# A change to a kernel

A Trainium2 kernel in Tile. Each change is traced through the code before it is run; then its result is given, and at the end why.

## The inputs

From the reference program:

~~~python
D_MODEL = 1024
BATCH = 1
SEQ = 512
DEPTH = 1
DEC_BATCH = 8
DEC_SEQ = 8
PAST_LEN = 4096
PAGE_SIZE = 128
P_DIM = 256
H_A = 4
DH_A = 64
E_A = 2 * DH_A
H_R = 4
K_R = 128
V_R = 128
HGRN_CHUNK = 32
Q_BLOCK = 128
N_GROUPS = 4
EXPERTS_PER_GROUP = 4
N_EXPERTS = N_GROUPS * EXPERTS_PER_GROUP
TOP_K = 2
D_EXPERT = 256
ROPE_THETA = 10000.0
EPS = 1e-6
NEG_INF = -1e30
ATT_WIDTH = H_A * E_A
REC_WIDTH = H_R * V_R
IN_WIDTHS = (2 * H_A * DH_A, 2 * H_A * DH_A, H_A * E_A, H_R * K_R, H_R * K_R, H_R * V_R, H_R * V_R, D_MODEL, D_MODEL)
D_IN = sum(IN_WIDTHS)
kernel_name = 'diffattn_hgrn2_hmoe_hybrid_step'
~~~

## The kernel

This version passes the check below. Parts that the changes do not touch are left out, as marked.

~~~python
from collections import defaultdict
from contextlib import ExitStack
import numpy as np
import concourse.bass as bass
import concourse.tile as tile
from concourse import mybir
F32 = mybir.dt.float32
F32R = mybir.dt.float32r
BF = mybir.dt.bfloat16
I32 = mybir.dt.int32
AF = mybir.ActivationFunctionType
ALU = mybir.AluOpType
AX = mybir.AxisListType
PSUM = bass.MemoryType.PSUM
D = 1024
SEQ = 512
NB = 8
T = 8
NT = SEQ + NB * T
HALF = NT // 2
# ... lines 21 to 23 left out
H = 4
# ... lines 25 to 29 left out
NE = 16
DE = 256
MAXOV = 8
# ... lines 33 to 85 left out
CAPS = {"F": 21, "G": 2}
NMR = 12
# ... lines 88 to 113 left out
    for tl in range(NE):
        r += [wkey(tl) + (0,), wkey(tl) + (1,)] + ([wkey(tl - 1) + (2,)] if tl else [])
    return r + [wkey(NE - 1) + (2,)] + [wkey(NE) + (c,) for c in range(3)] + [("pg", c) for c in range(4)]
MORDER = _morder()
class Event:
    def __init__(self):
        self.t = None
class Lane:
    def __init__(self, gen, prio, t=0.0):
        self.gen, self.prio, self.t, self.wait, self.done, self.eng = gen, prio, t, None, Event(), None
# ... lines 124 to 162 left out
class Kern:
    def __init__(self, tc, a, o):
# ... lines 165 to 168 left out
        nc.raw = r
        self.dma = Engine(self, None, None)
        nc.tensor = self.pe = Engine(self, r.tensor, _cost_pe)
        nc.vector = Engine(self, r.vector, _cost_dve)
        nc.scalar = Engine(self, r.scalar, _cost_act)
# ... lines 174 to 180 stand in the diff
        self.lanes.append(l)
        return l.done
    def run_lanes(self, until=None):
        while self.lanes if until is None else any(e.t is None for e in until):
            ok = [l for l in self.lanes if self.can(l)]
            if not ok:
                raise RuntimeError(f"lanes stuck: {[(l.gen.__name__, l.wait) for l in self.lanes]} {self.used}")
            now = [l for l in ok if l.t <= self.pe.clk]
            if now:
                l = min(now, key=lambda x: x.prio)
            else:
                l = min(ok, key=lambda x: x.t)
                self.pe.clk = l.t
            self.lane = l
            try:
                w = next(l.gen)
                l.wait = w
            except StopIteration:
                l.done.t = l.t
                self.lanes.remove(l)
            self.lane = None
    def can(self, l):
        w = l.wait
        if w is None:
            return True
        if isinstance(w, Event):
            if w.t is None:
                return False
            l.t = max(l.t, w.t)
            l.wait = None
            return True
        return self.used[w[0]] + (w[1]() if callable(w[1]) else w[1]) <= self.cap[w[0]]
    def set(self, ev):
        ev.t = self.lane.t
    def free(self, tag, n=1):
        self.used[tag] -= n
        assert self.used[tag] >= 0
    def take(self, tag):
        self.used[tag] += 1
        assert self.used[tag] <= self.cap[tag], tag
# ... lines 221 to 232 stand in the diff
        self.n += 1
        return pool.tile(list(shape), dt, name=f"{tag}_{self.n}", tag=tag)
    def small(self, shape, dt=F32, tag="sm"):
        self.n += 1
        w = int(np.prod(shape[1:]))
        return self.pS.tile(list(shape), dt, name=f"{tag}_{self.n}", tag=f"{tag}{w}", bufs=8 if tag == "sm" and w <= 16 else 4 if tag == "oh" else 1 if tag in ("al", "w", "wx", "d") else 2)
# ... lines 239 to 241 left out
    def aside(self, f):
        t, eng = self.lane.t, self.lane.eng
        f()
        e, self.lane.t, self.lane.eng = self.lane.t + 0.2, t, eng
        return e
    def split(self, hi, lo, src):
        self.nc.scalar.copy(hi, src)
        self.nc.vector.tensor_tensor(lo, src, hi.bitcast(F32), op=ALU.subtract)
    def rstd(self, ss, n, shape):
        nc = self.nc
        self.n += 1
        w = int(np.prod(shape[1:]))
        x, ti, y, tm = (self.pS.tile(list(shape), d, name=f"{t}_{self.n}", tag=f"{t}{w}", bufs=4)
# ... lines 255 to 260 left out
        for _ in range(3):
# ... lines 262 to 291 left out
    def setup_rest(self):
# ... lines 293 to 306 left out
        one = self.small([128, 1])
# ... lines 308 to 414 left out
    def issue_w(self, j):
        i, c = j // 2, slice(j % 2 * 512, j % 2 * 512 + 512)
        raw = self.tl("raw", [128, 512])
# ... lines 418 to 431 left out
    def lane_wsplit(self):
        for i in range(60):
            yield self.wrev[2 * i]
            kind, j = CHUNKS[i]
            if kind != "out" or j not in (4, 5):
                yield ("hi", 1)
                yield ("lo", 1)
                hi, lo = self.tl("hi", [128, 1024], F32R), self.tl("lo", [128, 1024], F32R)
            else:
                yield self.midev
                yield ("Hy", 2)
                hi, lo = self.tl("Hy", [128, 1024], F32R), self.tl("Hy", [128, 1024], F32R)
            self.wsp.append((hi, lo))
            for c in range(2):
                yield self.wrev[2 * i + c]
                sl = slice(c * 512, c * 512 + 512)
# ... lines 448 to 450 left out
    def in_proj(self, i):
        nc = self.nc
        sl = [slice(0, HALF), slice(HALF, NT)]
        c = CH_AT["in", i]
        yield self.wev[2 * c]
        hi, lo = (x.rearrange("p (k c) -> p k c", k=8) for x in self.wsp[c])
# ... lines 457 to 503 left out
    def lane_main(self):
        for i in range(44):
            yield from self.in_proj(i)
        self.free("H", 8)
        self.set(self.inev)
        yield from self.branches()
        yield from self.out_second()
    def lane_gates(self):
        yield self.gatego
        for b in (1, 0):
            for m in range(8):
                yield ("F", 4 if self.midev.t is None else 1 + 2 * (1 - b))
                g = self.f()
                i = IN_AT["gg" if b else "ga", m]
                yield self.gsev[i]
                self.gev[b, m].t = self.aside(lambda: self.nc.gpsimd.dma_start(g, self.g_d[i]))
                self.gt[b, m] = g
# ... lines 521 to 542 left out
    def lane_qkv(self):
# ... lines 544 to 549 left out
        rp = self.t(self.pR, [128, 256], F32, "pgt")
# ... lines 551 to 588 left out
    def lane_attn(self):
# ... lines 590 to 596 left out
        for h in range(4):
            yield self.hev[h]
            for qb in range(4):
# ... lines 600 to 609 left out
                for c in range(2):
# ... lines 611 to 613 left out
                    nc.vector.reduce_max(mx, s[:, :n], axis=AX.X)
# ... lines 615 to 623 left out
                self.pc.append(pc[0])
                self.set(self.pev[4 * h + qb])
    def lane_mid(self, waits, st):
# ... lines 627 to 641 stand in the diff
        qz = [self.tl("raw2", [128, 2, NB, 32]) for _ in range(2)]
        for x in qz:
# ... lines 644 to 660 left out
        st = self.stn = self.t(self.pR, [128, 2 * NB], F32, "pnst")
        nc.vector.reduce_max(st[:, :NB], sv, axis=AX.X)
        nc.vector.tensor_tensor(sv, sv, st[:, :NB, None].to_broadcast([128, NB, T]), op=ALU.subtract)
# ... lines 664 to 686 left out
    def lane_scores(self):
        nc = self.nc
        self.sm = [self.t(self.pR, [128, 5], F32, f"stm{i}") for i in range(2)]
        self.sl = [self.t(self.pR, [128, 5], F32, f"stl{i}") for i in range(2)]
# ... lines 691 to 697 left out
        for u in range(4 * NB):
# ... lines 699 to 705 left out
            sc = self.tl("sc", [128, 4, 128])
# ... lines 707 to 760 left out
    def lane_batches(self):
        yield self.newev
        yield self.setev
        for b in range(NB):
            yield self.accev[b]
            yield from self.finish_batch(b)
            self.set(self.finev[b])
    def finish_batch(self, b):
        nc = self.nc
        ob = self.ob[b]
        on = self.small([128, 128])
        bm = self.small([64, 128])
        sm, sl = self.sm[b % 2], self.sl[b % 2]
        xm, xt = self.xm, self.small([128, 32])
# ... lines 775 to 796 left out
        nc.vector.scalar_tensor_tensor(w, al, 1.0, sl, op0=ALU.mult, op1=ALU.mult, accum_out=dr)
# ... lines 798 to 835 left out
        self.at = [self.t(self.pR, [128, 128], F32, f"at{i}") for i in range(2)]
# ... lines 837 to 841 left out
    def split_y(self, b, h):
        yield ("H", 1)
        hl = self.tl("H", [128, 2, NT], F32R)
        y = self.y[b, h]
        if b:
            self.split(hl[:, 0], hl[:, 1], y)
        else:
            self.split(hl[:, 0, :SEQ], hl[:, 1, :SEQ], y[:, :SEQ])
            self.split(hl[:, 0, SEQ:], hl[:, 1, SEQ:], self.yas[:, h])
        self.free("F")
        self.ysp[b, h] = hl
        self.set(self.yev[b, h])
    def branches(self):
        nc = self.nc
        sl = [slice(0, HALF), slice(HALF, NT)]
        self.mg = []
        bank = 0
        for b in (1, 0):
            for m in range(8):
                i = CH_AT["br", (1 - b) * 4 + m // 2]
                yield self.wev[2 * i + 1]
                hi, lo = (x.rearrange("p (m k c) -> p m k c", m=2, k=4)[:, m % 2] for x in self.wsp[i])
# ... lines 864 to 870 stand in the diff
                    for k in range(4):
                        yield self.yev[b, k]
                        yh, yl = self.ysp[b, k][:, 0], self.ysp[b, k][:, 1]
                        nc.tensor.matmul(ps[:, :HALF], hi[:, k], yh[:, sl[n]], start=k == 0, stop=False)
                        nc.tensor.matmul(ps[:, :HALF], hi[:, k], yl[:, sl[n]], start=False, stop=False)
                        nc.tensor.matmul(ps[:, :HALF], lo[:, k], yh[:, sl[n]], start=False, stop=k == 3)
                    self.aside(lambda: nc.vector.scalar_tensor_tensor(g[:, sl[n]], g[:, sl[n]], 1.0, ps[:, :HALF], op0=ALU.add, op1=ALU.mult))
                    self.free(tag)
                if m % 2:
                    self.free("hi")
                    self.free("lo")
                if b == 0:
                    yield ("F", 2)
                    h, l = self.f(F32R), self.f(F32R)
                    def merge():
                        nc.gpsimd.tensor_tensor(g, g, gr, op=ALU.add)
                        nc.scalar.activation(h, g, AF.Copy, scale=0.5)
                        nc.vector.scalar_tensor_tensor(l, g, 0.5, h.bitcast(F32), op0=ALU.mult, op1=ALU.subtract)
                    e = self.aside(merge)
                    self.free("F", 2)
                    self.mg.append((h, l))
                    self.mgev[m].t = e
                self.set(self.brev[8 * (1 - b) + m])
            self.free("H", 4)
    def rows_setup(self):
        nc, a = self.nc, self.a
        W = self.tt
# ... lines 898 to 912 left out
        nc.vector.tensor_scalar(self.thr, self.cb("iota16")[:, 1:5], 128.0, None, op0=ALU.mult)
        self.tidx = W("tidx", 2, 5)
# ... lines 915 to 922 stand in the diff
    def lane_route(self, i):
        nc = self.nc
        t0, n = TOK[i]
        for j in range(2):
            yield self.xev1[2 * i + j]
            lg = self.lg[:n, i]
            yield ("F", 1)
            x1 = self.x1[i]
            xs = x1[:n, j * 512:j * 512 + 512]
            hT = self.f(w=512)
            self.aside(lambda: nc.scalar.activation(hT[:n], xs, AF.Square, accum_out=self.ssq[:n, i, j:j + 1]))
            yield ("aux", 1)
            p = self.tl("aux", (128, 4, 128))
            for k in range(4):
                nc.tensor.transpose(p[:, k, :n], xs[:, k * 128:k * 128 + 128], self.cb("ident")[:n, :n])
            nc.scalar.copy(hT.rearrange("p (k t) -> p k t", k=4)[:, :, :n], p[:, :, :n])
            self.free("aux")
            if j:
                def rstd():
                    ss = self.ssq[:n, i, 0:1]
                    nc.vector.tensor_tensor(ss, ss, self.ssq[:n, i, 1:2], op=ALU.add)
                    self.rr[i] = yield from self.rstd(ss, D, [n, 1])
                er = self.spawn(rstd(), self.lane.prio)
# ... lines 946 to 954 left out
            self.free("F")
        yield er
# ... lines 957 to 975 stand in the diff
                yield from self.mload(key, a["w_gu"][e, c] if c < 2 else a["w_dn"][e])
            elif key[2] == 0:
                yield self.ovev
                yield from self.lane_further(0)
        for c in range(4):
# ... lines 981 to 986 stand in the diff
            hi, lo = self.tl("mw", [128, 2048], F32R), self.tl("mw", [128, 2048], F32R)
            for c in range(2):
                yield self.mrev[key + (c,)]
                sl = slice(c * 1024, c * 1024 + 1024)
                raw = self.mraw[key + (c,)]
                if key[0] == "pg":
# ... lines 993 to 998 stand in the diff
            self.mw[key] = (hi, lo)
# ... lines 1000 to 1005 stand in the diff
                yield self.slev2
            yield ("X", 1)
            x = self.tl("X", [128, D])
            nc.gpsimd.indirect_dma_start(out=x, out_offset=None, in_=self.hf_d,
                                         in_offset=bass.IndirectOffsetOnAxis(ap=self.slots[:, tl:tl + 1], axis=0))
            self.xg[tl] = x
            self.set(self.xgev[tl])
            self.lane.t -= 1.5
    def lane_mt(self, tiles):
        nc = self.nc
        for tl in tiles:
            yield self.xgev[tl]
            yield ("xs", 1)
            x = self.xg[tl]
            xs = self.tl("xs", [128, 2, 8, 128], F32R)
            for g in range(2):
                yield ("tp", 1)
                p = self.tl("tp", (128, 4, 128))
                for k in range(4):
                    c0 = (4 * g + k) * 128
                    nc.tensor.transpose(p[:, k], x[:, c0:c0 + 128], self.cb("ident"))
                self.split(xs[:, 0, 4 * g:4 * g + 4], xs[:, 1, 4 * g:4 * g + 4], p)
                self.free("tp")
            self.free("X")
            self.xs[tl] = xs
            self.set(self.xsev[tl])
    def lane_gu(self, tiles):
        nc = self.nc
        for tl in tiles:
            w = wkey(tl)
            yield self.xsev[tl]
            yield ("gu", 1)
            xs = self.xs[tl]
            ps = self.tl("gu", [128, 512])
            for k in range(8):
                if k % 4 == 0:
                    yield self.mwev[w + (k // 4,)]
                elif k % 2 == 0:
                    yield
                wh, wl = (x[:, (k % 4) * 512:(k % 4) * 512 + 512] for x in self.mw[w + (k // 4,)])
                nc.tensor.matmul(ps, xs[:, 0, k], wh, start=k == 0, stop=False)
                nc.tensor.matmul(ps, xs[:, 0, k], wl, start=False, stop=False)
                nc.tensor.matmul(ps, xs[:, 1, k], wh, start=False, stop=k == 7)
                if k % 4 == 3:
                    self.free("mw", 2)
            self.free("xs")
            yield ("hd", 1)
            hid = self.tl("hd", [128, 2, DE])
            def act():
                nc.scalar.activation(hid[:, 0], ps[:, :DE], AF.Tanh, scale=0.5)
                nc.vector.scalar_tensor_tensor(hid[:, 0], hid[:, 0], 1.0, ps[:, :DE], op0=ALU.add, op1=ALU.mult)
                nc.vector.scalar_tensor_tensor(hid[:, 1], hid[:, 0], 0.5, ps[:, DE:], op0=ALU.mult, op1=ALU.mult)
            t = self.aside(act)
            self.free("gu")
            self.hid[tl] = hid
            self.hidev[tl].t = t
    def lane_dn(self, tiles):
        nc = self.nc
        for tl in tiles:
            w = wkey(tl) + (2,)
            yield self.hidev[tl]
            yield ("tp", 1)
            hid = self.hid[tl][:, 1]
            p = self.tl("tp", (128, 2, 128))
            for k in range(2):
                nc.tensor.transpose(p[:, k], hid[:, k * 128:k * 128 + 128], self.cb("ident"))
            yield ("hs", 1)
            hs = self.tl("hs", [128, 2, 2, 128], F32R)
            self.split(hs[:, 0], hs[:, 1], p)
            self.free("tp")
            self.free("hd")
            yield self.mwev[w]
            yield ("Yo", 1)
            y = self.tl("Yo", [128, D])
            for c in range(2):
                yield ("dn", 1)
                ps = self.tl("dn", [128, 512])
                for k in range(2):
                    wh, wl = (x[:, k * 1024 + c * 512:k * 1024 + c * 512 + 512] for x in self.mw[w])
                    nc.tensor.matmul(ps, hs[:, 0, k], wh, start=k == 0, stop=False)
                    nc.tensor.matmul(ps, hs[:, 0, k], wl, start=False, stop=False)
                    nc.tensor.matmul(ps, hs[:, 1, k], wh, start=False, stop=k == 1)
                t = self.aside(lambda: (nc.scalar.copy if c else nc.vector.tensor_copy)(y[:, c * 512:c * 512 + 512], ps))
                self.free("dn")
            self.free("mw", 2)
            self.free("hs")
            t0, self.lane.t = self.lane.t, t
            t = self.aside(lambda: nc.gpsimd.dma_start(self.y_d[tl * 128:tl * 128 + 128, :], y))
            self.lane.t = t0
            self.free("Yo")
        self.lane.t = t
    def moe_lanes(self, tiles, x=True):
        if x:
            self.spawn(self.lane_mx(tiles), 1)
        self.spawn(self.lane_mt(tiles), 2)
        self.spawn(self.lane_gu(tiles), 4)
        return self.spawn(self.lane_dn(tiles), 3)
    def lane_further(self, j):
        a = self.a
        e = self.nc.raw.values_load(self.ovx[0:1, j:j + 1], engines=[mybir.EngineType.SP], min_val=0, max_val=NE - 1)
        for c in range(3):
            src = a["w_gu"][bass.ds(e, 1), c] if c < 2 else a["w_dn"][bass.ds(e, 1)]
            yield from self.mload(("f", j, c), src.rearrange("o p n -> (o p) n"))
    def run(self):
        tc, nc = self.tc, self.nc
        EV = lambda n: [Event() for _ in range(n)]
        self.pools = {}
# ... lines 1113 to 1120 stand in the diff
        self.wraw, self.wsp, self.z, self.ks, self.vs_ = [], [], {}, [], []
        self.gsev, self.gev, self.gt = EV(44), {(b, m): Event() for b in range(2) for m in range(8)}, {}
        self.yev, self.ysp = {(b, h): Event() for b in range(2) for h in range(4)}, {}
        self.grow, self.x1, self.routed, self.rr = {}, [], 0, {}
# ... lines 1125 to 1130 stand in the diff
            one = lambda st, name, **k: st.enter_context(tc.tile_pool(name=name, bufs=1, **k))
            self.pK, self.pS = one(ctx, "pK"), one(ctx, "pS")
            dram = one(ctx, "dr", space=bass.MemoryType.DRAM)
            self.hf_d = dram.tile([NT, D], F32, name="hf_d")
            self.g_d = dram.tile([44, 128, NT], F32, name="g_d")
            self.y_d = dram.tile([NTL * 128, D], F32, name="y_d")
            self.pool(ctx, "pH", {"H": 8}, side="right")
# ... lines 1138 to 1178 stand in the diff
        nc = self.nc
        for h in range(4):
            ss = self.small([128, 4], F32, "pss")
            for qb in range(4):
# ... lines 1183 to 1194 left out
                self.used["p0"] -= 1
                nc.scalar.copy(pts[:, :n], pt[:, :qb + 1].rearrange("p k t -> p (k t)"))
                self.free("aux")
                yield ("aux", 1)
                po = self.tl("aux", (128, 128))
# ... lines 1200 to 1202 left out
                def end():
# ... lines 1204 to 1276 left out
    def lane_hblocks(self):
        nc = self.nc
        for h in range(4):
# ... lines 1280 to 1288 left out
            for blk in range(4):
# ... lines 1290 to 1300 left out
                st = []
# ... lines 1302 to 1312 left out
                po = self.tl("aux", [128, 128])
# ... lines 1314 to 1369 left out
            r = yield from self.rstd(ss, E, [128, 5])
# ... lines 1371 to 1377 left out
                nc.tensor.transpose(p1[:, i * 128:i * 128 + 128], y[:, i * 128:i * 128 + 128], self.cb("ident"))
            nc.tensor.transpose(p2, ys[:64], self.cb("ident")[:64, :64])
# ... lines 1380 to 1387 stand in the diff
            if self.held == 0 and h < 3:
                self.sure["hgrn"] = 3
    def tt(self, tag, *shape, dt=F32):
        return self.t(self.pT, [128, *shape], dt, tag)
    def lane_dispatch(self):
        nc, W = self.nc, self.tt
        V = nc.vector
        for e in self.lgev:
# ... lines 1396 to 1399 left out
        def argmax(v, oh, tag):
            m, eq, ix = W(tag, 5), W("eq", 5, 4), W("ix", 5)
            V.reduce_max(m, v, axis=AX.X)
            V.tensor_tensor(eq, v, bc(m[:, :, None], 5, 4), op=ALU.is_ge)
            V.scalar_tensor_tensor(eq, eq, -64.0, bc(self.io64[:, None, :], 5, 4), op0=ALU.mult, op1=ALU.add)
            V.tensor_reduce(ix, eq, axis=AX.X, op=ALU.min)
# ... lines 1406 to 1448 left out
        self.slots = self.t(self.pK, [128, NTL], I32, "slots")
        lo = W("lo", 16)
# ... lines 1451 to 1458 left out
        cnt, nov, inc, ovb, z16 = (W(t, 16) for t in ("cnt", "nov", "inc", "ovb", "z16"))
# ... lines 1460 to 1462 left out
        V.tensor_scalar(nov, cnt, 129.0, None, op0=ALU.is_ge)
        for k in range(2, 5):
            V.scalar_tensor_tensor(nov, cnt, 128.0 * k + 1, nov, op0=ALU.is_ge, op1=ALU.add)
        V.tensor_tensor_scan(inc, z16, nov, 0.0, op0=ALU.mult, op1=ALU.add)
        V.tensor_tensor(ovb, inc, nov, op=ALU.subtract)
# ... lines 1468 to 1475 left out
        self.ovx = self.t(self.pK, [128, MAXOV + 1], I32, "ovx")
# ... lines 1477 to 1489 left out
        po = self.tl("aux", (128, 2 * MAXOV))
# ... lines 1491 to 1494 left out
        V.scalar_tensor_tensor(self.slots[:, 16:], po[:, MAXOV:], 128.0, lo2, op0=ALU.mult, op1=ALU.add)
        self.free("aux")
        self.set(self.slev2)
        yield
        V.tensor_tensor(R.rearrange("p c i e -> p (c i) e"), ohf, bc(io16[:, None, :], 10, 16), op=ALU.mult)
        V.reduce_sum(ex, R.rearrange("p c i e -> p (c i) e"), axis=AX.X)
        V.scalar_tensor_tensor(x, ex, 16.0, o, op0=ALU.subtract, op1=ALU.subtract)
# ... lines 1502 to 1507 left out
        V.tensor_tensor(eg, lg[:, :, 0:4], bc(gm[:, :, None], 5, 4), op=ALU.subtract)
        V.tensor_tensor(d, v2, v1, op=ALU.subtract)
# ... lines 1510 to 1512 left out
        V.reduce_sum(se, eg, axis=AX.X)
        V.scalar_tensor_tensor(se, d, 1.0, se, op0=ALU.add, op1=ALU.mult)
        V.reciprocal(wt[:, :, 0], se)
        V.tensor_tensor(wt[:, :, 1], wt[:, :, 0], d, op=ALU.mult)
# ... lines 1517 to 1535 stand in the diff
            y = [self.tl("mr", [128, D]) for _ in range(2)]
            for c in range(2):
                nc.gpsimd.indirect_dma_start(out=y[c][:n], out_offset=None, in_=self.y_d,
# ... lines 1539 to 1545 stand in the diff
            for c in range(2):
                nc.vector.scalar_tensor_tensor(x[:n, s], ys[i][c][:n, s], self.wt[:n, i, c:c + 1], x[:n, s], op0=ALU.mult, op1=ALU.add)
            nc.scalar.activation(ys[i][1][:n, s], x[:n, s], AF.Square, accum_out=ss[i][:, h:h + 1])
        def turn(i, h):
            n = TOK[i][1]
            if h == 0:
                xs[i] = self.tl("xs", [128, 2, 8, 128], F32R)
            p = self.tl("tp", (128, 4, 128))
# ... lines 1554 to 1556 left out
            nc.scalar.copy(xs[i][:, 0, 4 * h:4 * h + 4, :n], p[:, :, :n])
            return p
        def low(i, h, p):
            n, g = TOK[i][1], slice(4 * h, 4 * h + 4)
            nc.vector.tensor_tensor(xs[i][:, 1, g, :n], p[:, :, :n], xs[i][:, 0, g, :n].bitcast(F32), op=ALU.subtract)
            self.free("tp")
        def mul(i, j, k0, k1):
            n = TOK[i][1]
            if k0 == 0:
                ps[i, j] = self.tl("gu", [128, 512])
# ... lines 1567 to 1638 left out
        ple(4, 1)
        mixed([last(4)], [])
# ... lines 1641 to 1659 stand in the diff
            self.nc.vector.tensor_tensor(
                q[:, :, a].rearrange("p x (t c) -> p x t c", c=2),
                self.qrep.rearrange("p h d n -> p (h d) n")[:, :, b * T:b * T + T, None].to_broadcast([128, 8, T, 2]),
# ... lines 1663 to 1669 stand in the diff
        for j in range(1, MAXOV):
            r0 = (NE + j) * 128
            nc.gpsimd.dma_start(self.y_d[r0:r0 + 128, :].rearrange("p (a n) -> p a n", a=2), z[:, None, :].to_broadcast([128, 2, 512]))
        self.free("F")
    def lane_x1(self):
        nc = self.nc
        yield self.yev[0, 3]
        for i, (t0, n) in enumerate(TOK):
            yield ("H", 1)
# ... lines 1679 to 1686 stand in the diff
        self.xev1[2 * i + j].t = self.aside(lambda: self.nc.vector.tensor_tensor(xs, xs, ps[:n], op=ALU.add))
    def out_mul(self, i, j, k, ps):
# ... lines 1689 to 1691 left out
        for m, w, st, sp in ((mh, wh, k == 0, False), (mh, wl, False, False), (ml, wh, False, k == 7)):
            self.nc.tensor.matmul(ps[:n], m[:, t0:t0 + n], w, start=st, stop=sp)
    def lane_out(self):
        yield self.midev
        tags = ("acc", "sc", "aux", "aux", "aux")
        ps = []
        for t in tags:
            yield (t, 1)
            ps.append(self.tl(t, [128, 512]))
        for c in range(4):
            yield self.wev[2 * CH_AT["out", c] + 1]
            for k in (2 * c, 2 * c + 1):
                yield self.mgev[k]
            for i in range(5):
                for k in (2 * c, 2 * c + 1):
                    self.out_mul(i, 0, k, ps[i])
                if c == 3:
                    yield self.x1ev[i]
                    self.out_add(i, 0, ps[i])
                    self.free(tags[i])
                yield
            self.free("hi")
            self.free("lo")
        self.set(self.outev)
    def out_second(self):
        yield self.outev
        for i in range(5):
            yield ("in", 1)
            ps = self.tl("in", [128, 512])
            for k in range(8):
                if i == 0:
                    yield self.wev[2 * CH_AT["out", 4 + k // 2] + 1]
                elif k % 2 == 0:
# ... lines 1725 to 1728 left out
        self.free("Hy", 4)
        self.free("hi", 2)
        self.free("lo", 2)
# ... lines 1732 to 1746 stand in the diff
            for s in (slice(0, 512), slice(512, D)):
# ... lines 1748 to 1764 stand in the diff
                for k in range(2):
                    nc.tensor.matmul(p[:n], ps[:, 0, k, :n], hi[k][:, sl], start=k == 0, stop=False)
                    nc.tensor.matmul(p[:n], ps[:, 0, k, :n], lo[k][:, sl], start=False, stop=False)
                    nc.tensor.matmul(p[:n], ps[:, 1, k, :n], hi[k][:, sl], start=False, stop=k == 1)
                self.aside(lambda: nc.scalar.copy(o[:n, sl], p[:n]))
                self.free("in")
            self.free("F")
# ... lines 1772 to 1777 stand in the diff
    part = lambda w: f(w.reshape(-1, 128, w.shape[-1]).transpose(1, 0, 2))
    r = {}
    xt = np.concatenate([x["x_prompt"].reshape(SEQ, D), x["x_sample"].reshape(NB * T, D)], 0)
    r["xtok"] = f(xt)
    r["xT"] = part(xt.T)
    p = np.concatenate([x["p_prompt"].reshape(SEQ, -1), x["p_sample"].reshape(NB * T, -1)], 0)
    r["pT"] = part(p.T)
    w = x["w_in"][0].reshape(8, 128, -1)
    r["w_in"] = f(np.stack([w[:, :, c:c + 128].transpose(1, 0, 2).reshape(128, 1024) for c in IN_COLS]))
    kc = x["cache_k"][0].reshape(-1, 32, 4, H, 2, 2, 32)
# ... lines 1788 to 1796 left out
    wr = np.concatenate([x["w_route_group"][0], x["w_route_expert"][0], np.zeros((D, 12), np.float32)], 1)
# ... lines 1798 to 1802 left out
    gu = np.concatenate([x["w_exp_gate"][0], x["w_exp_up"][0]], -1)
# ... lines 1804 to 1831 left out
~~~

## The check

Each version is built for the chip and then run in the instruction-level simulator with its race detector on. The run must end, and the outputs must be finite and agree with the reference within bounds. A version can fail by a data race, a semaphore race, a deadlock, NaN or inf, wrong values, a read of memory that it has not written, or a refusal by the build. The simulator fills memory that was never written with NaN and refuses most reads of bytes that still belong to an earlier tile. Tile gives a tile its slot at its first write; tiles of one tag take their slots in the order in which the code first writes them, while other ready work may be reordered; a deadlock over slots is found when the kernel is built. The race detector takes semaphore waits and drains, with what follows from them, as order. Queue order serves between TensorE's matmuls and transposes, except in the row-tile case below; on another engine it does not order a compute instruction's write after an earlier compute instruction's read, whatever the distance. It also counts as data races, when nothing orders them, two engines on one PSUM bank and 32-partition quadrant, reads included; two matmuls from different row tiles of one tiling mode into one bank and quadrant; and two Pool instructions in which different Q7 cores both read or both write the same 16 partitions, the cores being counted from each operand's start partition. A wait on an engine's compute instruction covers its earlier compute instructions. Most reads of SBUF or PSUM bytes last written under another tensor's name are refused, padding included.

## Change 1, to the kernel above

~~~diff
--- before.py
+++ after.py
@@ -174,7 +174,7 @@
         nc.gpsimd = Engine(self, r.gpsimd, lambda *x: 1.0)
         nc.sync = Engine(self, r.sync, lambda *x: 0.1)
         self.lanes, self.lane = [], None
-        self.cap, self.used = {}, {}
+        self.cap, self.used, self.bufs = {}, {}, {}
         self.sure, self.held = {"qkv": 2, "attn": 5, "hgrn": 3}, 0
     def spawn(self, gen, prio):
         l = Lane(gen, prio, self.lane.t if self.lane else 0.0)
@@ -221,12 +221,12 @@
     def pool(self, st, name, tags, **kw):
         p = st.enter_context(self.tc.tile_pool(name=name, bufs=1, **kw))
         for k, v in tags.items():
-            self.cap[k], self.used[k] = v, 0
+            self.cap[k], self.used[k], self.bufs[k] = v, 0, v
             self.pools[k] = p
     def tl(self, tag, shape, dt=F32):
         self.n += 1
         self.take(tag)
-        return self.pools[tag].tile(list(shape), dt, name=f"{tag}_{self.n}", tag=tag, bufs=self.cap[tag])
+        return self.pools[tag].tile(list(shape), dt, name=f"{tag}_{self.n}", tag=tag, bufs=self.bufs[tag])
     def f(self, dt=F32, w=NT):
         return self.tl("F", [128, w], dt)
     def t(self, pool, shape, dt=F32, tag=None):
@@ -627,15 +627,15 @@
         for w in waits:
             yield w
         st.close()
-        self.pool(self.c1, "pB", {"Hy": 4})
-        self.pT = self.c1.enter_context(self.tc.tile_pool(name="pT", bufs=1))
+        self.pool(self.ca, "pB", {"Hy": 4})
         self.pool(self.ctx, "pP", {"po": 2}, side="right")
         self.pool(self.ctx, "pX", {"mr": NMR}, side="right")
+        self.cap["mr"] -= 2
+        self.pT = self.c1.enter_context(self.tc.tile_pool(name="pT", bufs=1, side="right"))
         self.set(self.midev)
+        for h in range(4):
+            yield from self.split_y(0, h)
         self.rows_setup()
-        for b in (1, 0):
-            for h in range(4):
-                yield from self.split_y(b, h)
     def new_tokens(self):
         nc = self.nc
         yield ("raw2", 2)
@@ -864,7 +864,7 @@
                 yield self.gev[b, m]
                 g, gr = self.gt[b, m], self.gt[1, m]
                 for n in range(2):
-                    tag = ("in", "in", "sc")[bank % 3]
+                    tag = "in" if self.midev.t is None else ("in", "in", "sc")[bank % 3]
                     bank += 1
                     yield (tag, 1)
                     ps = self.tl(tag, [128, 512])
@@ -915,8 +915,8 @@
         nc.vector.tensor_copy(self.tidx, self.cb("iota16")[:, None, :5].to_broadcast([128, 2, 5]))
         self.lg, self.ssq = W("lg", 5, 32), W("ssq", 5, 2)
         nc.vector.memset(self.lg[64:, 4], 0.0)
-    def grow_load(self, i, tag="H"):
-        g = self.tl(tag, [128, D])
+    def grow_load(self, i):
+        g = self.tl("mr", [128, D])
         e = self.aside(lambda: self.nc.sync.dma_start(g, self.a["grows"][i:i + 1, :].to_broadcast([128, D])))
         self.grow[i] = g
         return e
@@ -957,19 +957,21 @@
         r = self.rr[i]
         nc.vector.scalar_tensor_tensor(lg, lg, r, self.brow[:n], op0=ALU.mult, op1=ALU.add)
         self.set(self.lgev[i])
-        yield ("H", 1)
-        hf = self.tl("H", [128, D])
+        yield ("mr", 1)
+        hf = self.tl("mr", [128, D])
         def end():
             nc.vector.scalar_tensor_tensor(hf[:n], x1[:n], r, self.grow[0][:n], op0=ALU.mult, op1=ALU.mult)
             nc.sync.dma_start(self.hf_d[t0:t0 + n, :], hf[:n])
         self.aside(end)
-        self.free("H")
+        self.free("mr")
         self.routed += 1
         if self.routed == 5:
-            self.free("H")
+            self.free("mr")
+            self.mres = 0
     def lane_mdma(self):
         a = self.a
         yield self.plev
+        yield self.brev[3]
         for key in MORDER[:-4]:
             if key[0] == "e":
                 _, e, c = key
@@ -981,6 +983,7 @@
             yield from self.mload(("pg", c), a["w_pg"][c])
     def lane_msplit(self, keys):
         nc = self.nc
+        yield self.gapev
         for key in keys:
             yield self.mrev[key + (0,)]
             yield ("mw", 2)
@@ -993,6 +996,9 @@
                     g = self.smalls[:, SM["g_ple"][0] + 2 * key[1] + c:][:, 0:1]
                     nc.scalar.activation(hi[:, sl], raw, AF.Copy, scale=g)
                     nc.vector.scalar_tensor_tensor(lo[:, sl], raw, g, hi[:, sl].bitcast(F32), op0=ALU.mult, op1=ALU.subtract)
+                elif self.slev.t is None:
+                    nc.scalar.copy(hi[:, sl], raw)
+                    nc.gpsimd.tensor_tensor(lo[:, sl], raw, hi[:, sl].bitcast(F32), op=ALU.subtract)
                 else:
                     self.split(hi[:, sl], lo[:, sl], raw)
                 self.free("mr")
@@ -1000,6 +1006,7 @@
             self.set(self.mwev[key])
     def lane_mx(self, tiles):
         nc = self.nc
+        yield self.gapev
         yield self.slev
         for tl in tiles:
             if tl == NE:
@@ -1113,8 +1120,8 @@
         self.go, self.kvgo, self.rbev, self.qev, self.newev, self.slev, self.slev2, self.ovev, self.kvend = EV(9)
         self.xev, self.wrev, self.wev, self.zev, self.kev, self.vev = EV(8), EV(120), EV(120), EV(44), EV(128), EV(64)
         self.xev1, self.hev, self.accev, self.finev, self.ptev = EV(10), EV(4), EV(NB), EV(NB), EV(4 * NB)
-        self.cbev, self.midev, self.setev, self.inev, self.gatego, self.outev, self.plev = EV(7)
-        self.mgev, self.brev, self.x1ev, self.mn = EV(8), EV(16), EV(5), 0
+        self.cbev, self.midev, self.setev, self.inev, self.gatego, self.outev, self.plev, self.gapev = EV(8)
+        self.mgev, self.brev, self.x1ev, self.yrev, self.mres = EV(8), EV(16), EV(5), EV(4), 3
         self.lgev = EV(5)
         self.qbd = {}
         self.pev, self.pc, self.hpev, self.hp, self.y = EV(16), [], EV(4), {}, {}
@@ -1125,6 +1132,7 @@
         self.mrev, self.mwev = defaultdict(Event), defaultdict(Event)
         self.mraw, self.mw, self.xg, self.xs, self.hid, self.pw = {}, {}, {}, {}, {}, []
         self.xgev, self.xsev, self.hidev = EV(NTL), EV(NTL), EV(NTL)
+        tiles = list(range(NE + 1))
         with ExitStack() as ctx:
             self.ctx = ctx
             ctx.enter_context(tc.manual_schedule())
@@ -1138,41 +1146,40 @@
             with ExitStack() as c1:
                 self.c1 = c1
                 self.pool(c1, "psA", {"in": 2, "sc": 2, "acc": 1, "aux": 3}, space=PSUM)
-                self.pJ = one(c1, "pJ")
-                self.pool(c1, "pA", {**CAPS, "raw": 3, "hi": 2, "lo": 2})
-                ck = ExitStack()
+                self.ca, ck = ExitStack(), ExitStack()
+                self.pJ = one(self.ca, "pJ")
+                self.pool(self.ca, "pA", {**CAPS, "raw": 3, "hi": 2, "lo": 2})
                 self.pR, self.pQ = one(ck, "pR"), one(ck, "pQ")
                 self.pool(ck, "pKV", {"K": 5, "V": 3, "P": 1, "pt": 2, "ob": 2, "raw2": 3, "S": 5})
-                ends, alls = [], []
+                mid, gap, alls = [self.inev], [], []
                 lanes = [(self.lane_start(), 0), (self.lane_wdma(), 0), (self.lane_kv(), 0), (self.lane_setup(), 0),
                          (self.lane_wsplit(), 0), (self.lane_scores(), 1), (self.lane_values(), 1),
-                         (self.lane_batches(), 1), (self.lane_dispatch(), 0), *((self.lane_route(i), 0) for i in range(5)),
+                         (self.lane_batches(), 1), (self.lane_dispatch(), 0), *((self.lane_route(i), 2) for i in range(5)),
                          (self.lane_qkv(), 1), (self.lane_attn(), 1), (self.lane_pv(), 1), (self.lane_hprep(), 1),
-                         (self.lane_hblocks(), 1), (self.lane_gates(), 0), (self.lane_x1(), 0), (self.lane_main(), 0),
-                         (self.lane_out(), 0), (self.lane_zero(), 0), (self.lane_ple(), 0)]
+                         (self.lane_hblocks(), 1), (self.lane_yr(), 0), (self.lane_gates(), 0), (self.lane_x1(), 0),
+                         (self.lane_main(), 2), (self.lane_out(), 0), (self.lane_zero(), 2), (self.lane_ple(), 2)]
                 for k, (g, w) in enumerate(lanes):
                     e = self.spawn(g, k)
                     alls.append(e)
                     if w:
-                        ends.append(e)
-                alls.append(self.spawn(self.lane_mid(ends + [self.inev], ck), 8))
+                        (None, mid, gap)[w].append(e)
+                alls.append(self.spawn(self.lane_mid(mid, ck), 8))
+                alls.append(self.spawn(self.lane_gap(gap), 8))
                 self.spawn(self.lane_mdma(), 0)
+                self.spawn(self.lane_msplit(MORDER), 50)
+                self.spawn(self.lane_mx(tiles), 1)
                 self.run_lanes(alls)
-            with ExitStack() as c2:
-                self.c2 = c2
-                self.pool(c2, "psB", {"tp": 2, "gu": 2, "dn": 4}, space=PSUM)
-                self.pool(c2, "pXg", {"X": 2})
-                tiles = list(range(NE + 1))
-                self.spawn(self.lane_mx(tiles), 1)
-                self.run_lanes(self.xgev[:2])
-                self.further()
-                self.pool(c2, "pM", {"mw": 8, "xs": 2})
-                c3 = ExitStack()
-                self.pool(c3, "pN", {"hd": 2, "hs": 2, "Yo": 2})
-                self.spawn(self.lane_msplit(MORDER), 0)
-                moe = self.moe_lanes(tiles, False)
-                self.spawn(self.lane_tail(moe, c3), 0)
-                self.run_lanes()
+            self.pool(ctx, "psB", {"tp": 2, "gu": 2, "dn": 4}, space=PSUM)
+            self.pool(ctx, "pN", {"hd": 2, "hs": 2, "Yo": 2})
+            self.run_lanes(self.xgev[:1])
+            for k, n in (("mr", 2), ("mw", 2), ("X", 1)):
+                self.cap[k] += n
+            self.further()
+            for l in self.lanes:
+                l.prio = min(l.prio, 1)
+            moe = self.moe_lanes(tiles, False)
+            self.spawn(self.lane_tail(moe), 0)
+            self.run_lanes()
     def more(self, n, who=None):
         return ("F", lambda: n + sum(v for k, v in self.sure.items() if k != who))
     def lane_pv(self):
@@ -1380,8 +1387,8 @@
             def end():
                 nc.vector.scalar_tensor_tensor(z[:, :SEQ], p1, self.hgrec, z[:, :SEQ], op0=ALU.mult, op1=ALU.mult)
                 nc.vector.scalar_tensor_tensor(z[:, SEQ:], p2, self.hgrec, z[:, SEQ:], op0=ALU.mult, op1=ALU.mult)
-            self.aside(end)
             self.y[1, h] = z
+            self.yrev[h].t = self.aside(end)
             self.free("aux", 2)
             self.free("F", 6)
             self.held -= 1
@@ -1517,19 +1524,15 @@
         self.wt = wt
     def mload(self, key, src):
         for c in range(2):
-            if self.mn < 12:
-                yield self.brev[self.mn + 2]
-            self.mn += 1
-            yield ("mr", 1)
+            yield ("mr", lambda: 1 + self.mres)
             raw = self.tl("mr", [128, 1024])
             t = self.aside(lambda: self.nc.sync.dma_start(raw, src[:, c * 1024:c * 1024 + 1024]))
             self.mraw[key + (c,)] = raw
             self.mrev[key + (c,)].t = t
-    def lane_tail(self, moe, st):
+    def lane_tail(self, moe):
         nc = self.nc
         yield moe
         yield self.mwev["pg", 3]
-        st.close()
         yield ("mr", 11)
         ys, ss, xs, ps, r2 = [], [], {}, {}, {}
         for i, (t0, n) in enumerate(TOK):
@@ -1539,7 +1542,7 @@
                                              in_offset=bass.IndirectOffsetOnAxis(ap=self.rows[:n, c * 5 + i:c * 5 + i + 1], axis=0))
             ys.append(y)
             ss.append(self.small([128, 4], F32, f"s4{i}_")[:n])
-        self.grow_load(1, "mr")
+        self.grow_load(1)
         half = lambda h: slice(h * 512, h * 512 + 512)
         def add(i, h):
             n, x, s = TOK[i][1], self.x1[i], half(h)
@@ -1641,19 +1644,18 @@
         store(4)
     def further(self):
         nc, tc = self.nc, self.tc
-        keep = self.lanes, dict(self.cap), dict(self.used), dict(self.pools)
+        keep = self.lanes, dict(self.used)
         self.lanes = []
-        with ExitStack() as st:
-            self.pool(st, "pO", {"mr": 6, "mw": 6, "X": 1, "xs": 1, "hd": 1, "hs": 1, "Yo": 1})
-            nov = nc.raw.values_load(self.ovx[0:1, MAXOV:MAXOV + 1], min_val=0, max_val=MAXOV)
-            with ExitStack() as si:
-                for j in range(1, MAXOV):
-                    si.enter_context(tc.If(nov > j))
-                    self.spawn(self.lane_further(j), 0)
-                    self.spawn(self.lane_msplit([("f", j, c) for c in range(3)]), 0)
-                    self.moe_lanes([NE + j])
-                    self.run_lanes()
-        self.lanes, self.cap, self.used, self.pools = keep
+        nov = nc.raw.values_load(self.ovx[0:1, MAXOV:MAXOV + 1], min_val=0, max_val=MAXOV)
+        with ExitStack() as si:
+            for j in range(1, MAXOV):
+                si.enter_context(tc.If(nov > j))
+                self.spawn(self.lane_further(j), 0)
+                self.spawn(self.lane_msplit([("f", j, c) for c in range(3)]), 0)
+                self.moe_lanes([NE + j])
+                self.run_lanes()
+        assert self.used == keep[1]
+        self.lanes = keep[0]
     def query(self, b):
         q = self.qbd[b] = self.t(self.pQ, [128, 8, 2, 16], F32, f"qbd{b % 2}")
         for a in range(2):
@@ -1663,7 +1665,7 @@
                 self.cb("camask")[:, None, None, 2 * a:2 * a + 2].to_broadcast([128, 8, T, 2]), op=ALU.mult)
     def lane_zero(self):
         nc = self.nc
-        yield self.brev[12]
+        yield self.outev
         yield ("F", 1)
         z = self.f(w=512)
         nc.gpsimd.memset(z, 0.0)
@@ -1679,8 +1681,9 @@
             x1 = self.tl("H", [128, D])
             self.x1ev[i].t = self.aside(lambda: nc.sync.dma_start(x1[:n], self.a["xtok"][t0:t0 + n, :]))
             self.x1.append(x1)
-        yield ("H", 1)
+        yield ("mr", 1)
         self.grow_load(0)
+        self.mres -= 1
     def out_add(self, i, j, ps):
         n = TOK[i][1]
         xs = self.x1[i][:n, j * 512:j * 512 + 512]
@@ -1732,15 +1735,14 @@
         self.free("F", 16)
     def lane_ple(self):
         nc, a = self.nc, self.a
-        yield self.brev[1]
-        yield ("mr", 6)
+        yield self.midev
         raw, hi, lo = ([self.tl("mr", [128, D], d) for _ in range(2)] for d in (F32, F32R, F32R))
         self.set(self.plev)
-        e = [self.aside(lambda: nc.gpsimd.dma_start(raw[k], a["w_pl"][:, k])) for k in range(2)]
         yield ("G", 2)
         rp = [self.tl("G", [128, NT]) for _ in range(2)]
-        for k in range(2):
-            nc.gpsimd.dma_start(rp[k], a["pT"][:, k])
+        e = [self.aside(lambda: nc.sync.dma_start(raw[k], a["w_pl"][:, k])) for k in range(2)]
+        e += [self.aside(lambda: nc.sync.dma_start(rp[k], a["pT"][:, k])) for k in range(2)]
+        yield self.yev[0, 3]
         for k in range(2):
             self.lane.t = max(self.lane.t, e[k])
             yield
@@ -1748,17 +1750,17 @@
                 self.split(hi[k][:, s], lo[k][:, s], raw[k][:, s])
                 yield
             self.free("mr")
-        yield self.outev
         for i, (t0, n) in enumerate(TOK):
-            yield ("F", 1)
+            if i > 1:
+                yield self.x1ev[4]
+            tag = "po" if i < 2 else "H"
+            yield (tag, 1)
+            o = self.tl(tag, [128, D])
+            yield ("F", 3)
             ps = self.tl("F", [128, 2, 2, 128], F32R)
             for k in range(2):
                 self.split(ps[:, 0, k, :n], ps[:, 1, k, :n], rp[k][:, t0:t0 + n])
-            tag = "po" if i < 2 else "H"
-            yield (tag, 1)
-            o = self.tl(tag, [128, D])
             for j in range(2):
-                yield self.brev[15]
                 yield ("in", 1)
                 p = self.tl("in", [128, 512])
                 sl = slice(j * 512, j * 512 + 512)
@@ -1772,6 +1774,20 @@
             self.pw.append(o)
         self.free("G", 2)
         self.free("mr", 4)
+    def lane_yr(self):
+        yield self.inev
+        for h in range(4):
+            yield self.yrev[h]
+            yield from self.split_y(1, h)
+    def lane_gap(self, waits):
+        for w in waits:
+            yield w
+        self.ca.close()
+        self.pool(self.ctx, "pXg", {"X": 2})
+        self.pool(self.ctx, "pM", {"mw": 8, "xs": 2})
+        self.cap["X"] -= 1
+        self.cap["mw"] -= 2
+        self.set(self.gapev)
 def host(inputs):
     x = {k: np.asarray(v) for k, v in inputs.items()}
     f = lambda v: np.ascontiguousarray(v)
~~~

### Trace

1. The hunks in diff order.
- `bufs` dict: it keeps for Tile's `bufs` the count given at pool creation, and `cap` becomes a separate, adjustable count.
- `lane_mid`: pB moves to `self.ca`; pT moves to the right side, after pP and pX; `cap["mr"] -= 2`; only `split_y(0, h)`; `rows_setup()` moves after the splits.
- `branches`: PSUM tag "in" before `midev`.
- `grow_load`, `lane_route`, `lane_x1`: grow and `hf` move from "H" to "mr"; `mres` reserve.
- `lane_mdma` waits for `brev[3]`; `mload` asks for `1 + mres`.
- `lane_msplit`, `lane_mx` wait for `gapev`; new GpSimd low split.
- `run`: `ca` holds pJ, pA; new lanes; psB, pN on `ctx`; caps raised; `further()` after `xgev[:1]`.
- `lane_hblocks` sets `yrev`; `lane_tail` loses `st.close()`.
- `further` loses pO and shares the outer pools.
- `lane_zero` waits for `outev`.
- `lane_ple`: earlier start, sync-queue loads, reordered tags.
- New `lane_yr`, `lane_gap` (closes `ca`, opens pXg, pM).

2. Pool nesting. Left side: pK, pS, then pJ, pA (`ca`), then pR, pQ, pKV (`ck`). `ck` closes in `lane_mid`, pB opens on `ca`, and `ca.close()` releases pB, pA, pJ in reverse. pXg, pM, later pN follow on `ctx`. Right side: pH, pP, pX, pT; `c1` closes pT first. psA closes with `c1`, then psB opens with 2+2+4 = 8 banks. Each side stays last-in first-out.

3. Space after the gap, per partition. pH 8 × 4608 B = 36 KiB; pP 8; pX 48; pXg 8; "mw" 8 × 8 = 64; "xs" 2 × 8 = 16; pN: "hd" 4, "hs" 4, "Yo" 8. Sum 196 KiB plus pK and pS. The old final phase held the same 196 KiB. After the gap, while `c1` is open, the sum is 180 KiB plus pK, pS and pT, since pN opens after pT closes. `lane_tail` no longer frees pN, but its printed tiles use existing tags; the total cannot be formed further because the tail's lines are left out.

4. Does `ca.close()` release tiles still in use? `gap` holds the five routes, `lane_main`, `lane_zero` and `lane_ple`. `lane_out` sets `outev`, which `out_second` waits for inside `lane_main`. `lane_gates` ends before `gev[0, 7]`, which `branches` consumes. `lane_mid`'s F reads end at `yev[0, 3]`. `lane_dispatch` allocates through `tt` (pT), pK and "aux", all alive past the gap. The printed users of pA all finish first.

5. `rows_setup` ordering. `split_y(0, 3)` calls `self.set(self.yev[b, h])` and returns with no yield, so `rows_setup()` is traced in the same step. `lane_route` needs `xev1`, which needs `x1ev`, which needs `yev[0, 3]`. So `lg`, `ssq` exist and the memset precedes any route.

6. Tag "H", cap 8. `lane_yr` waits for `inev`, set after `self.free("H", 8)`, and takes 4. `lane_mid` takes 4 more: 8. `branches` frees 4 after b = 1. `lane_x1` takes x1[0..3], and x1[4] after b = 0 frees 4. Use is then 5; `lane_ple` i = 2, 3, 4 waits for `x1ev[4]` and takes 3, giving 8. `hf` and grow have left the tag, so the count closes exactly at the cap.

7. Tag "mr", cap 10 of 12 slots. `lane_ple` takes 6 at `midev` without a yield; `lane_mdma` is behind `plev`, so use is 0 there. `mload` admits while used + 1 + 3 ≤ 10, so one raw: used 7. `lane_x1` takes grow: 8, `mres` 2. `lane_ple` frees two raws: 6, and `mload` refills to 8. A route takes `hf`: 9, and frees it. After five routes `mres` = 0. The prefetched raws wait for `gapev`, and none of the gap lanes waits on them. While the cap is 10, the traced live count stays below 12, so a slot is always free or about to be released.

8. Can `lane_ple` starve the merges of "F"? It asks `("F", 3)` and holds one tile, leaving two, which matches `yield ("F", 2)` in `branches`. `o` is taken before F, so a wait on "H" holds no F tile. While holding F it needs "in", which `branches` frees in every n trip. Before `midev`, `lane_gates` asks for 4, leaving 3. The early b = 1 pass needs no F, and its `tag` is freed under the same name it was taken.

9. Sync-queue loads. `raw[k]` and `rp[k]` are F32 tiles, and the host arrays `pT` pass through `f`, a contiguity call; the inputs' DRAM dtype lines are left out. The Trainium skill, "DMA: Bandwidth & Descriptors", ties casting to the GpSimd queue and says a float32r destination always casts. These destinations are F32, so a plain copy is legal from SP.

10. The new instruction `nc.gpsimd.tensor_tensor(lo[:, sl], raw, hi[:, sl].bitcast(F32), op=ALU.subtract)`. All operands are SBUF, 128 partitions from 0, so core k touches partitions 16k to 16k+15 in every operand. `raw` comes from a DMA and `hi[:, sl]` from `nc.scalar.copy`, both tracked reads. Pool neighbours (`lane_zero`'s memset, the merge add, gathers) use other tiles. The output dtype is F32R; whether Pool may write float32r, the Trainium skill does not say. This stays open as a possible refusal. The branch runs between `gapev` and `slev`: dispatch starts after the last `lgev`, so whether it is traced depends on the lanes' clock.

11. `further` inside If, slots. On entry `xgev[0]` is set: one "X" tile is live with its reader traced after the If, cap raised to 2, 2 slots. "mw": at most 6 held, cap now 8. "mr": at most 10 held, cap 12. For j = 1: chunk 0 loads two raws (12), `lane_msplit` takes two "mw" (8) and frees each raw; `lane_gu` at k = 3 frees 2; chunk 1 follows, freed at k = 7; chunk 2 is freed in `lane_dn`. One spare "X" serves `lane_mx([NE + 1])`. `slev` is set, so `self.split` runs. `assert self.used == keep[1]` holds: every take is freed. j = 7 repeats this six levels deeper.

12. An outer lane holding a half-written tile at entry? `lane_msplit` may have taken `hi`, `lo` and be parked on `mrev[key + (1,)]`. Slots come at first write, and unwritten tiles hold none, which only leaves more room. If `hi` and `lo` were created before the If but first written after it, the order of first writes still follows the code. Tiles written before the If keep their slots. The If needs 2+2+1 slots, which the lowered caps reserve.

13. Rows of `y_d`. `lane_zero` writes rows (16+j) × 128 for j = 1..7, now after `outev`; it is in `gap`, so it is traced before `further` overwrites them and before the tail gathers. `hf_d` stores precede `lane_mx` in trace order through `gapev`. `lane_further(0)` now may be traced earlier, but sits behind `yield self.ovev`, and `ovx` lives in pK. `lane_msplit` cannot reach pM before `gapev`.

14. Weighing. The counts for "H", "mr", "mw", "X" and "F" close on the printed lines. No certain fault appears. Possible ones, in order met: a build refusal for the Pool F32R write or for space, then a slot deadlock where If-scoped tiles share tags with live outer tiles. The riskiest new access is that sharing, closed by `self.cap["X"] -= 1`, `self.cap["mw"] -= 2` and `self.cap["mr"] -= 2`. The forecast is a pass.

Verdict before the run: it passes the check (chance of passing: 60 in 100).

### Result

The version deadlocked.

~~~text
DeadlockException: Deadlock detected!
Tile mr_1472_10006 (needed by I-9995, BassTileConditionalBlock from kernel.py::1650) is waiting for a slot of tag 'mr' of pool 'pX' (bufs=12); only 10 of that tag's slots are held (by mr_1247_8641, mr_1309_9059, mr_1385_9636, mr_1415_9754, mr_1416_9756, mr_1417_9758, mr_1467_9952, mr_1468_9954, mr_1469_9956, mr_1470_9958), but this control-flow block can't start until as many are free as its body uses.
If the tiles on a line above must be live at the same time, raise bufs= for their tag or give some of them another tag.
  line 1844, in kernel: with tile.TileContext(nc) as tc:
~~~

## Trying a fix

The conditional block of `further` wants tag 'mr' of pool 'pX'. Ten of its 12 slots are held, `mr_1247` to `mr_1470`, likely the prefetched raws whose splits are traced only after the block. `mr_1472` belongs to the body. Step 11 reckoned two slots enough, since `take` never passes 12; the refusal with two free shows that the block is charged for more, before it starts. Each level writes six raws, and seven levels nest. Dropping pO set this off: a reserve in `cap` does not divide a shared tag. A repair can give the body tags on which no outer tile is live. The same slip stands at "mw" and "X". No second pO is sure to fit, so existing slots are divided: "fr", "fw", and the idle "Yo" for the body's gather.

~~~diff
--- before.py
+++ after.py
@@ -630,6 +630,5 @@
         self.pool(self.ca, "pB", {"Hy": 4})
         self.pool(self.ctx, "pP", {"po": 2}, side="right")
-        self.pool(self.ctx, "pX", {"mr": NMR}, side="right")
-        self.cap["mr"] -= 2
+        self.pool(self.ctx, "pX", {"mr": NMR - 1, "fr": 1}, side="right")
         self.pT = self.c1.enter_context(self.tc.tile_pool(name="pT", bufs=1, side="right"))
         self.set(self.midev)
@@ -987,6 +986,8 @@
         for key in keys:
             yield self.mrev[key + (0,)]
-            yield ("mw", 2)
-            hi, lo = self.tl("mw", [128, 2048], F32R), self.tl("mw", [128, 2048], F32R)
+            body = key[0] == "f" and key[1] > 0
+            tw = "fw" if body or key[-1] == 2 else "mw"
+            yield (tw, 2)
+            hi, lo = self.tl(tw, [128, 2048], F32R), self.tl(tw, [128, 2048], F32R)
             for c in range(2):
                 yield self.mrev[key + (c,)]
@@ -1002,5 +1003,5 @@
                 else:
                     self.split(hi[:, sl], lo[:, sl], raw)
-                self.free("mr")
+                self.free("fr" if body else "mr")
             self.mw[key] = (hi, lo)
             self.set(self.mwev[key])
@@ -1012,6 +1013,7 @@
             if tl == NE:
                 yield self.slev2
-            yield ("X", 1)
-            x = self.tl("X", [128, D])
+            tag = "Yo" if tl > NE else "X"
+            yield (tag, 1)
+            x = self.tl(tag, [128, D])
             nc.gpsimd.indirect_dma_start(out=x, out_offset=None, in_=self.hf_d,
                                          in_offset=bass.IndirectOffsetOnAxis(ap=self.slots[:, tl:tl + 1], axis=0))
@@ -1034,5 +1036,5 @@
                 self.split(xs[:, 0, 4 * g:4 * g + 4], xs[:, 1, 4 * g:4 * g + 4], p)
                 self.free("tp")
-            self.free("X")
+            self.free("Yo" if tl > NE else "X")
             self.xs[tl] = xs
             self.set(self.xsev[tl])
@@ -1055,5 +1057,5 @@
                 nc.tensor.matmul(ps, xs[:, 1, k], wh, start=False, stop=k == 7)
                 if k % 4 == 3:
-                    self.free("mw", 2)
+                    self.free("fw" if tl > NE else "mw", 2)
             self.free("xs")
             yield ("hd", 1)
@@ -1095,5 +1097,5 @@
                 t = self.aside(lambda: (nc.scalar.copy if c else nc.vector.tensor_copy)(y[:, c * 512:c * 512 + 512], ps))
                 self.free("dn")
-            self.free("mw", 2)
+            self.free("fw", 2)
             self.free("hs")
             t0, self.lane.t = self.lane.t, t
@@ -1173,6 +1175,5 @@
             self.pool(ctx, "pN", {"hd": 2, "hs": 2, "Yo": 2})
             self.run_lanes(self.xgev[:1])
-            for k, n in (("mr", 2), ("mw", 2), ("X", 1)):
-                self.cap[k] += n
+            self.cap["X"] += 1
             self.further()
             for l in self.lanes:
@@ -1525,6 +1526,7 @@
     def mload(self, key, src):
         for c in range(2):
-            yield ("mr", lambda: 1 + self.mres)
-            raw = self.tl("mr", [128, 1024])
+            tag = "fr" if key[0] == "f" and key[1] else "mr"
+            yield (tag, lambda: 1 + self.mres)
+            raw = self.tl(tag, [128, 1024])
             t = self.aside(lambda: self.nc.sync.dma_start(raw, src[:, c * 1024:c * 1024 + 1024]))
             self.mraw[key + (c,)] = raw
@@ -1785,7 +1787,6 @@
         self.ca.close()
         self.pool(self.ctx, "pXg", {"X": 2})
-        self.pool(self.ctx, "pM", {"mw": 8, "xs": 2})
+        self.pool(self.ctx, "pM", {"mw": 6, "fw": 2, "xs": 2})
         self.cap["X"] -= 1
-        self.cap["mw"] -= 2
         self.set(self.gapev)
 def host(inputs):
~~~

The body now writes only "fr", "fw", "Yo" and tags still idle at the block. Outside, "fw" first serves a down chunk, which the six "mw" slots hold back until `lane_gu` runs. Pool totals are unchanged, the tail keeps its 11 "mr", and `("pg", 2)` goes to "fw", leaving six "mw" for the other three. The risk lies in left-out tail lines that might free "mw" or take a twelfth "mr", and in the untested Pool write of F32R. A pass is likelier than not. Chance of passing: 66 in 100.

The patched version passed the check.

The run confirms that tags with no outer tile live admit the block; the patched version was not run on a chip. The patch cures the fault for the check. It divides slots that change 1 shared: the body loads through one "fr" slot; outside the body, gate and up chunks keep six slots and down chunks two, the same two that all of the body's chunks use. The message names "mr" alone, and the "mw" and "X" changes were not tested alone, so that the same slip stands at those tags is not shown. `self.cap["X"] -= 1` now reserves a slot that no body tile takes.

## Why change 1 failed

The deciding rule is in the message: the block "can't start until as many are free as its body uses". The count is not printed, but two are not enough, although `used` keeps only two body tiles live at once.

Before the change, pO gave the body its own tags, all free at entry. `self.lanes = []` parks the readers of outer tiles until after the block, so waiting frees nothing.

On a chip. The build stops while the instructions are being ordered, so no program exists and nothing reaches a chip.

The trace in hindsight. Step 12 went wrong: "The If needs 2+2+1 slots, which the lowered caps reserve." It rests on step 11, which counted peak live tiles with the kernel's own `used` and `cap`. Those are trace-time counters. The trace assumed, unchecked, that Tile admits a conditional block on that peak.

The printed code showed the risk. The removed pO had `"mr": 6`, one level's 3 × 2 raws in a private pool. Step 1 noted the loss of pO, but no step asked what it guaranteed.

Step 14 named this sharing as the riskiest access and took the lowered caps to close it, which they do not. Step 10's open question is not the reported fault: the GpSimd F32R line also stands in the patched version, though neither run shows whether its branch was traced. Step 8 says that `branches` frees "in" in every n trip; after `midev` every third trip takes and frees "sc" instead, but the reported fault does not turn on it.

To carry over. When a change makes a `tc.If` body allocate from a tag whose outer tiles are read only after the block, do not take the body's peak live count as the number of free slots it needs: two free slots of twelve did not admit a body with two tiles live at once. A margin in the kernel's own counter closes this only if it leaves as many slots free at entry as Tile counts for the body; a tag wholly free at entry did here.
